# A change to a kernel

A Trainium2 kernel in Tile. Each change is traced through the code before it is run; then its result is given, and at the end why.

## The inputs

From the reference program:

~~~python
D_MODEL = 1024
BATCH = 1
SEQ = 256
DEPTH = 2
N_MIXERS = 2
D_FF = 2816
HG_HEADS = 8
HG_KEY = D_MODEL // HG_HEADS
HG_VAL = D_MODEL // HG_HEADS
HG_CHUNK = 64
FOX_HEADS = 16
FOX_HEAD_DIM = D_MODEL // FOX_HEADS
Q_BLOCK = 128
N_HG_LAYERS = (DEPTH + 1) // 2
N_FOX_LAYERS = DEPTH // 2
EPS = 1e-6
MASK_VALUE = -1e30
MIN_GATE = 1e-30
N_A_LAYERS = DEPTH // 2
N_B_LAYERS = DEPTH - N_A_LAYERS
CONV_WIDTH = 3
N_HEADS = 16
N_KV_GROUPS = 4
HEADS_PER_GROUP = N_HEADS // N_KV_GROUPS
HEAD_DIM = D_MODEL // N_HEADS
N_BRANCH = 3
CMP_BLOCK = 32
CMP_STRIDE = 16
CMP_HIDDEN = 2 * HEAD_DIM
SLC_BLOCK = 64
N_SELECT = 16
WINDOW = 512
N_BUCKETS = 32
MAX_EXACT = N_BUCKETS // 2
MAX_DISTANCE = 4096
NEG = -1e30
BIG = 1e30
_drawn_inputs = setup_inputs
def setup_inputs(seed=0):
    out = dict(first_inputs(seed))
    for name, value in second_inputs(seed + 1).items():
        if name != "x":
            out[name + "_2"] = value
    return out
def setup_inputs(seed=0):
    import zlib
    import numpy as np
    out = dict(_drawn_inputs(seed))
    spreads = {}
    factors = {'fox_q_norm_g': 5.418,
     'fox_k_norm_g': 6.003,
     'ffn1_norm_2': 5.656,
     'ffn2_norm_2': 8.0,
     'attn_q_norm_2': 8.0,
     'kv_norm_2': 8.0,
     'k_norm_2': 8.0,
     'cmp_pe_k_2': 8.0,
     'cmp_pe_v_2': 27.456,
     'rel_bias_2': 4.354}
    for name, (base, spread) in spreads.items():
        noise = np.random.default_rng([zlib.crc32(name.encode()), seed]).standard_normal(out[name].shape)
        drawn = base * np.exp(spread * noise) if base else spread * noise
        out[name] = __import__('jax').numpy.asarray(drawn.astype(out[name].dtype))
    for name, factor in factors.items():
        out[name] = (out[name] * factor).astype(out[name].dtype)
    return out
~~~

## The kernel

This version passes the check below. Parts that the changes do not touch are left out, as marked.

~~~python
import math
from contextlib import ExitStack
import concourse.bass as bass
import concourse.tile as tile
from concourse import mybir
from concourse._compat import with_exitstack
F32 = mybir.dt.float32
F32R = mybir.dt.float32r
U32 = mybir.dt.uint32
I32 = mybir.dt.int32
AF = mybir.ActivationFunctionType
ALU = mybir.AluOpType
AX = mybir.AxisListType
PSUM = bass.MemoryType.PSUM
DRAM = bass.MemoryType.DRAM
D = 1024
T = 256
FF = 2816
NU = FF // 256
EPS = 1e-6
FAR = 1e30
LEVELS = (1, 2, 4, 8, 16, 32, 64)
PHASES = (
# ... lines 24 to 37 left out
NSITE = 13
V_G = 0
V_LB = V_G + NSITE * 8
V_QN = V_LB + 8
V_KN = V_QN + 1
V_AQN = V_KN + 1
V_K2N = V_AQN + 1
V_CONV = V_K2N + 3
V_PE = V_CONV + 24
NV = V_PE + 32
R_GN = 0
R_BF = R_GN + 128
NR = R_BF + 16
C_ID = 0
C_ONE = 128
C_TRI = 256
C_FAR = 384
C_VALID = 512
NC_ = 514
def positions():
    return [(2 * (c // 4) + half) * 4 + c % 4 for c in range(8) for half in range(2)]
# ... lines 59 to 61 left out
    def block(i):
        return range(256 * i, 256 * i + 256)
    def heads(j):
        return [h * 64 + d for h in pos[4 * j:4 * j + 4] for d in range(64)]
# ... lines 66 to 99 left out
class Builder:
    def __init__(self, ctx, tc, a, out, phases):
# ... lines 102 to 104 left out
        def pool(name, bufs=1, **kw):
            return ctx.enter_context(tc.tile_pool(name=name, bufs=bufs, **kw))
# ... lines 107 to 125 left out
    def width(self, i):
        return 1024 if len(self.pieces[i][3]) < 256 else 2048
    def load(self, parts=1):
        i = self.dma_i
        if i >= self.n:
            return
        w = self.width(i)
        r = self.wraw.tile([128, 2048], F32, name="wr", tag="wr")
        self.raw[i] = r
        self.dma_i += 1
        for q in range(parts):
            s = slice(w // parts * q, w // parts * (q + 1))
            self.nc.sync.dma_start(r[:, s], self.a["W"][i, :, s])
            yield
    def prep(self):
        i = self.prep_i
        nc = self.nc
        if self.part == 0:
            self.hl[i] = (
                self.whl.tile([128, 2048], F32R, name="wh", tag="wh"),
                self.whl.tile([128, 2048], F32R, name="wl", tag="wl"),
# ... lines 147 to 150 left out
        nc.scalar.copy(h[:, s], r[:, s])
        eng = nc.gpsimd if self.part in self.pool_parts else nc.vector
        eng.tensor_tensor(l[:, s], r[:, s], h[:, s].bitcast(F32), op=ALU.subtract)
        self.part += 1
# ... lines 155 to 160 left out
    def get(self):
        i = self.use_i
        while self.prep_i <= i:
            self.prep()
        self.use_i += 1
        return self.hl.pop(i)
    def done(self, k=1):
        self.done_i += k
    def pump(self):
        if self.t >= self.next_prep:
            if not self.hold and self.prep_i < self.n and self.prep_i < self.done_i + 4 and self.prep_i <= self.use_i + 2:
                self.prep()
            self.next_prep = self.t + 950.0
    def step(self):
        task = min(self.bg, key=lambda q: q[1])
        try:
            task[1] = self.t + next(task[0])
        except StopIteration:
            self.bg.remove(task)
    def tick(self):
        self.pump()
        while self.bg and min(q[1] for q in self.bg) <= self.t:
            self.step()
    def spawn(self, gen, after=0.0):
        task = [gen, self.t + after]
        self.bg.append(task)
        return task
    def finish(self, *tasks):
        while any(q in self.bg for q in tasks):
            self.t = max(self.t, min(q[1] for q in self.bg))
            self.pump()
            self.step()
    def await_(self, *tasks):
        while any(q in self.bg for q in tasks):
            yield 300.0
    def bank(self, ring, dtype=F32):
        ring = tuple(ring)
        k = self.ring_at.get(ring, 0)
        self.ring_at[ring] = (k + 1) % len(ring)
        b = ring[k]
        return self.psum.tile([128, 512], dtype, name=f"b{b}", tag=f"b{b}")
    def comp(self, ring):
        return [i for i in range(8) if i not in ring]
    def mm(self, out, lhsT, rhs, start=True, stop=True, cost=0.0):
        self.nc.tensor.matmul(out, lhsT, rhs, start=start, stop=stop, skip_group_check=True)
        self.t += cost
    def transpose(self, out, in_):
        n = in_.shape[0]
        self.nc.tensor.transpose(out, in_, self.c("ID")[:n, :n])
        self.t += 109.0
    def c(self, name):
        at = {"ID": C_ID, "ONE": C_ONE, "TRI": C_TRI, "FAR": C_FAR}[name]
        return self.consts[:, at:at + 128]
    def mm_w(self, out, w, k, s, start, stop, xs):
        h, l = w
        xh, xl = xs
        self.mm(out, h[:, k, s], xh[:, k], start, False, 109.0)
        self.mm(out, h[:, k, s], xl[:, k], False, False, 109.0)
        self.mm(out, l[:, k, s], xh[:, k], False, stop, 109.0)
    def mm_x(self, out, w, k, j, start, stop, xs):
        h, l = w
        xh, xl = xs
        s = slice(128 * j, 128 * j + 128)
        self.mm(out, xh[:, k, s], h[:, k], start, False, 109.0)
        self.mm(out, xh[:, k, s], l[:, k], False, False, 109.0)
        self.mm(out, xl[:, k, s], h[:, k], False, stop, 109.0)
    def proj(self, kinds, xs, outer=False, stats=None):
# ... lines 228 to 232 left out
        def one(i, c, k):
            o = banks[i][:, 256 * c:256 * c + 256]
            start = k == 0 and (c == 0 or not outer)
            if kinds[i] == "w":
                self.mm_w(o, ws[i], k, slice(128 * c, 128 * c + 128), start, k == 7, xs)
            else:
                self.mm_x(o, ws[i], k, c, start, k == 7, xs)
            self.tick()
        if outer:
# ... lines 242 to 248 left out
            self.done(len(kinds))
        else:
            for i in range(len(kinds)):
                for c in range(2):
# ... lines 253 to 256 left out
    def mini(self, n, xs, ring=None):
# ... lines 258 to 265 left out
        zT = self.sm.tile([128, 256], F32, name="zT", tag="dg", bufs=1)
        nc.scalar.copy(zT[:n], b[:n, :256])
        def turn(ring):
            b2 = self.bank(ring)
            for j in range(2):
                self.transpose(b2[:, n * j:n * j + n], zT[:n, 128 * j:128 * j + 128])
            return b2
# ... lines 273 to 286 left out
    def begin_site(self, site):
        pl = self.kvx if site == 9 and self.kvx else self.act
        self.site = site
        self.xs = (
            pl.tile([128, 8, 256], F32R, name="xh", tag="xh", bufs=1),
            pl.tile([128, 8, 256], F32R, name="xl", tag="xl", bufs=1),
        )
        self.ssum = self.sm.tile([128, 512], F32, name="ssum", tag="ssum", bufs=1)
    def split_hi(self, d, site, xs):
        g = self.vec[:, V_G + 8 * site + d:V_G + 8 * site + d + 1]
        self.nc.scalar.activation(xs[0][:, d], self.x[:, d], AF.Copy, scale=g)
    def split_lo(self, d, site, xs):
        g = self.vec[:, V_G + 8 * site + d:V_G + 8 * site + d + 1]
        self.nc.vector.scalar_tensor_tensor(
            xs[1][:, d], self.x[:, d], g, xs[0][:, d].bitcast(F32), op0=ALU.mult, op1=ALU.subtract)
    def enter(self, i):
# ... lines 303 to 305 left out
        for e in ([i - 1] if i else []) + ([3] if i == 3 else []):
            sq = self.ssum if e == 0 else self.sm.tile([128, 512], F32, name="sq", tag="sq", bufs=2)
# ... lines 308 to 310 left out
            elif e:
                nc.gpsimd.tensor_tensor(self.ssum, self.ssum, sq, op=ALU.add)
        late = list(range(2 * i - 2, 2 * i)) if i else []
        if i == 3:
            late += [6, 7]
        for d in late:
            self.split_lo(d, self.site, self.xs)
    def leave(self, acc, factor, nxt):
# ... lines 319 to 321 left out
        def done(i):
            x = self.x[:, 2 * i:2 * i + 2].rearrange("p d t -> p (d t)")
            nc.vector.scalar_tensor_tensor(x, acc[i], factor, x, op0=ALU.mult, op1=ALU.add)
            if nxt is not None:
                self.enter(i)
            else:
                nc.sync.dma_start(
                    self.out[256 * i:256 * i + 256, :].rearrange("(d p) t -> p d t", p=128), self.x[:, 2 * i:2 * i + 2])
        return done
    def rsqrt(self, src, n, out, tag, f, eps=None):
        nc = self.nc
        h = self.sm.tile([128, f], F32, name="rs_h", tag=tag + "h")
        t = self.sm.tile([128, f], F32, name="rs_t", tag=tag + "t")
        if eps:
            view, half = eps
            nc.vector.scalar_tensor_tensor(view(h), view(src), 0.5 / n, half, op0=ALU.mult, op1=ALU.add)
        else:
            nc.vector.tensor_scalar(h, src, 0.5 / n, 0.5 * EPS, op0=ALU.mult, op1=ALU.add)
        nc.vector.tensor_scalar(out.bitcast(I32), h.bitcast(I32), -0.5, float(0x5F3759DF - 0x400000), op0=ALU.mult, op1=ALU.add)
# ... lines 341 to 345 left out
    def stats(self, spread, ring=None):
# ... lines 347 to 353 left out
        self.rn = self.sm.tile([128, 2], F32, name="rn", tag="rn", bufs=2)
        h = self.rsqrt(b[:, 0:2], D, self.rn, "st", 2)
        if not spread or self.site == 9:
            self.eps2 = self.sm.tile([128, 8], F32, name="eps2", tag="eps2")
            nc.vector.tensor_scalar(
                self.eps2.rearrange("p (j h) -> p j h", j=2), h[:, :, None].to_broadcast([128, 2, 4]), EPS, None, op0=ALU.mult)
        if spread:
            dg = self.sm.tile([128, 2, 128], F32, name="dg", tag="dg", bufs=1)
# ... lines 362 to 364 left out
    def spread(self):
        b, dg = self.spread_in
        nc = self.nc
        for j in range(2):
            self.mm(b[:, 256 + 128 * j:384 + 128 * j], self.c("ONE"), dg[:, j], cost=218.0)
        self.rb = self.sm.tile([128, 256], F32, name="rb", tag="rb", bufs=1)
        nc.scalar.copy(self.rb, b[:, 256:512])
    def rb2(self):
        return self.rb[:, None, :].to_broadcast([128, 2, 256])
    def ffn(self, nxt):
        nc, tc = self.nc, self.tc
        P, A = self.P, self.comp(self.P)
        xs = self.xs
        with tc.tile_pool(name="ffn", bufs=2, reuse_waits="tile") as pl:
            acc = None
            prev = None
            for u in range(NU):
                if u == 0 and self.site != 10:
                    banks = self.proj("ww", xs, outer=True, stats=lambda: self.stats(True))
                    self.spread()
                else:
                    banks = self.proj("w", xs)
                g1 = pl.tile([128, 2, 256], F32, name="g1", tag="g1")
                nc.vector.tensor_tensor(g1, banks[0].rearrange("p (c t) -> p c t", c=2), self.rb2(), op=ALU.mult)
                sg = pl.tile([128, 2, 256], F32, name="sg", tag="sg")
# ... lines 390 to 393 left out
                av = pl.tile([128, 2, 256], F32, name="av", tag="av")
                nc.vector.tensor_tensor(av, banks[1].rearrange("p (c t) -> p c t", c=2), sg, op=ALU.mult)
                ah = pl.tile([128, 2, 256], F32R, name="ah", tag="ah")
                al = pl.tile([128, 2, 256], F32R, name="al", tag="al")
# ... lines 398 to 407 left out
    def out_mixer(self, zs, nxt, ring=None):
        ring = ring or self.P
        acc = [self.bank(ring) for _ in range(4)]
        for j in range(4):
            z = zs(j)
            done = self.leave(acc, 1.0, nxt) if j == 3 else None
            self.proj_out(acc, j, j == 0, j == 3, z, done)
        self.P = self.comp(ring)
    def to_feature(self, pl, zn, ring):
        nc = self.nc
        b = self.bank(ring)
        for c in range(2):
            for j in range(2):
                self.transpose(b[:, 256 * c + 128 * j:256 * c + 128 * j + 128], zn[:, j, 128 * c:128 * c + 128])
        zh = pl.tile([128, 2, 256], F32R, name="zh", tag="zh", bufs=4)
        zl = pl.tile([128, 2, 256], F32R, name="zl", tag="zl", bufs=4)
        bb = b.rearrange("p (c t) -> p c t", c=2)
        nc.scalar.copy(zh, bb)
        nc.vector.tensor_tensor(zl, bb, zh.bitcast(F32), op=ALU.subtract)
        return zh, zl
    def hg(self, nxt):
        nc, tc = self.nc, self.tc
        xs = self.xs
        P, B = self.P, self.comp(self.P)
        with tc.tile_pool(name="hg", bufs=2, reuse_waits="tile") as pl:
            masks = pl.tile([128, 576], F32, name="masks", tag="masks", bufs=1)
# ... lines 434 to 436 left out
            scs = [pl.tile([128, 6, 128], F32, name=f"sc{i}", tag=f"sc{i}", bufs=1) for i in range(2)]
            for s in scs:
                nc.gpsimd.memset(s, 0.0)
            on = pl.tile([128, 2, 1024], F32, name="on", tag="on", bufs=1)
            pace = (3600.0, 3600.0, 3600.0, 3000.0)
            tiles = [(j, h) for j in range(2) for h in range(2)]
            def levels(p, qs, kk, ff, v):
# ... lines 444 to 450 left out
                for m in LEVELS[:-1]:
                    f = pl.tile([128, 2, 128 // m], F32, name=f"f{m}", tag=f"f{m}", bufs=2)
# ... lines 453 to 493 left out
                sq = pl.tile([128, 4, 128], F32, name="osq", tag="osq", bufs=1)
                ss = pl.tile([128, 4], F32, name="oss", tag="oss")
                for g in range(4):
                    nc.scalar.activation(sq[:, g], o[:, 128 * g:128 * g + 128], AF.Square, accum_out=ss[:, g:g + 1])
                rs = pl.tile([128, 4], F32, name="ors", tag="ors")
# ... lines 499 to 505 left out
            def gated(p, gs, zs):
                yield from self.await_(tasks[p])
                nc.gpsimd.tensor_tensor(gs, gs, on[:, :, 256 * p:256 * p + 256], op=ALU.mult)
                yield 3000.0
                zs[p] = self.to_feature(pl, gs, B)
            tasks = []
            for p in range(4):
                if p == 0:
                    bq, bz = self.proj("ww", xs, outer=True, stats=lambda: self.stats(True))
                    self.spread()
                else:
                    (bq,) = self.proj("w", xs)
                q1 = pl.tile([128, 2, 256], F32, name="q1", tag="q1", bufs=1)
# ... lines 519 to 521 left out
                qs = pl.tile([128, 2, 256], F32, name="qs", tag="qs")
# ... lines 523 to 526 left out
                z1 = pl.tile([128, 2, 256], F32, name="z1", tag="z1", bufs=1)
                nc.vector.tensor_tensor(z1, bz.rearrange("p (c t) -> p c t", c=2), self.rb2(), op=ALU.mult)
                ff = pl.tile([128, 2, 256], F32, name="ff", tag="ff")
                kk = pl.tile([128, 2, 256], F32, name="kk", tag="kk")
# ... lines 531 to 538 left out
                v = pl.tile([128, 2, 256], F32, name="v", tag="v")
# ... lines 540 to 544 left out
            for p in range(4):
                (bg,) = self.proj("x", xs)
                gs = pl.tile([128, 2, 256], F32, name="gs", tag="gs", bufs=3)
# ... lines 548 to 553 left out
            def z(j):
                self.finish(zt[j])
                return zs[j]
            self.out_mixer(z, nxt)
    def nat_heads(self, pl, banks, tags, stag="nsq"):
        nc = self.nc
        n = len(banks)
        ss = pl.tile([128, 8 * n], F32, name="nss", tag="nss")
        rs = pl.tile([128, 8 * n], F32, name="nrs", tag="nrs")
        for i, b in enumerate(banks):
            sq = pl.tile([128, 8, 64], F32, name="nsq", tag=stag, bufs=1)
            nc.scalar.activation(sq, b.rearrange("p (g d) -> p g d", d=64), AF.Square)
            nc.vector.tensor_reduce(ss[:, 8 * i:8 * i + 8], sq, AX.X, ALU.add)
        def view(a):
            return a.rearrange("p (i q) -> p i q", q=8)
# ... lines 569 to 571 left out
        for i, b in enumerate(banks):
            qn = pl.tile([128, 2, 256], F32, name="qn", tag=tags[i])
# ... lines 574 to 579 left out
    def turn(self, qn, ring):
        b = self.bank(ring)
        for c in range(2):
            for j in range(2):
                self.transpose(b[:, 256 * c + 128 * j:256 * c + 128 * j + 128], qn[:, j, 128 * c:128 * c + 128])
        return b.rearrange("p (c t) -> p c t", c=2)
    def fox(self, nxt):
        nc, tc = self.nc, self.tc
        xs = self.xs
        P, B = self.P, self.comp(self.P)
        O, X = P[3:], B
        PA, PB, PC = 5500.0, 2200.0, 7500.0
        self.ring_at[tuple(P)] = self.ring_at[tuple(P[:3])] = 0
        with tc.tile_pool(name="fox", bufs=2, reuse_waits="tile") as pl:
            kzs = [pl.tile([128, 2, 2, 256], F32, name=f"kz{i}", tag=f"kz{i}", bufs=1) for i in range(2)]
# ... lines 595 to 597 left out
            on = pl.tile([128, 2, 1024], F32, name="on", tag="on", bufs=1)
            ct = pl.tile([128, 2, 16], F32, name="ct", tag="ct", bufs=1)
            cd = self.dram.tile([16, 256], F32, name="cd", tag="cd")
            qg = pl.tile([128, 1], F32, name="qg", tag="qg", bufs=1)
            nc.vector.tensor_scalar(qg, self.vec[:, V_QN:V_QN + 1], -0.125, None, op0=ALU.mult)
            def forget(turn):
                yield 1000.0
                b2 = turn(X)
                y = pl.tile([128, 2, 16], F32, name="y", tag="fy", bufs=1)
                e = pl.tile([128, 2, 16], F32, name="e", tag="fe", bufs=1)
                u = pl.tile([128, 2, 16], F32, name="u", tag="fu", bufs=1)
                r = pl.tile([128, 2, 16], F32, name="r", tag="fr", bufs=1)
# ... lines 610 to 630 left out
                cn = pl.tile([16, 256], F32, name="cn", tag="nsq", bufs=1)
# ... lines 632 to 635 left out
            def bias(j):
                if j > 1:
                    yield from self.await_(tasks[j - 2])
                bc = bcs[j] = pl.tile([128, 4, 3, 128], F32, name="bc", tag="bc")
# ... lines 640 to 650 left out
            def group(j, qn, kn, v):
# ... lines 652 to 655 left out
                qT = pl.tile([128, 2, 256], F32, name="qT", tag="qT")
# ... lines 657 to 662 left out
                for half in range(2):
                    s = slice(64 * half, 64 * half + 64)
                    nc.scalar.activation(kz[s, :, half], b[s], AF.Copy, scale=self.vec[s, V_KN:V_KN + 1])
                yield 2500.0 if j else 10000.0
                yield from self.await_(bts[j], *tasks[max(j - 1, 0):j])
                bc = bcs[j]
                sums = pl.tile([128, 2, 4], F32, name="sums", tag="sums")
# ... lines 670 to 675 left out
                rs = pl.tile([128, 2, 4], F32, name="rs", tag="rs")
# ... lines 677 to 682 left out
            def pair(j, c, qT, kz, bc, v, sums, ob):
# ... lines 684 to 687 left out
                p1 = pl.tile([128, 2, 256], F32, name="p1", tag="p1")
                p0 = pl.tile([128, 2, 128], F32, name="p0", tag="p0")
                mx = pl.tile([128, 2, 2], F32, name="mx", tag="mx")
# ... lines 691 to 703 left out
                pT = pl.tile([128, 2, 384], F32, name="pT", tag="pT", bufs=2)
# ... lines 705 to 719 left out
            def gated(j, gs, zs):
                while len(exped) < 8:
                    yield 300.0
                nc.scalar.activation(gs, gs, AF.Sigmoid)
                yield from self.await_(tasks[j])
                nc.vector.tensor_tensor(gs, gs, on[:, :, 256 * j:256 * j + 256], op=ALU.mult)
                yield 2000.0
                zs[j] = self.to_feature(pl, gs, X)
            tasks = []
            for j in range(4):
                if j == 0:
# ... lines 731 to 733 left out
                    ftask = self.spawn(forget(turn))
                else:
                    (qn,) = self.nat_heads(pl, self.proj("x", xs), ("qn",))
                    self.P = P[:3]
# ... lines 738 to 741 left out
                v = pl.tile([128, 2, 256], F32, name="v", tag="v")
# ... lines 743 to 746 left out
            for j in range(4):
                (bg,) = self.proj("x", xs)
                gs = pl.tile([128, 2, 256], F32, name="gs", tag=("qn", "kn")[j % 2])
# ... lines 750 to 752 left out
            def z(j):
                self.finish(zt[j])
                return zs[j]
# ... lines 756 to 758 left out
    def conv(self, nxt):
        nc, tc = self.nc, self.tc
        xs = self.xs
        with tc.tile_pool(name="conv", bufs=2, reuse_waits="tile") as pl:
            us = [pl.tile([128, 2, 258], F32, name=f"u{i}", tag=f"u{i}", bufs=1) for i in range(2)]
# ... lines 764 to 766 left out
            for p in range(4):
                if p == 0:
                    bb, bc = self.proj("ww", xs, outer=True, stats=lambda: self.stats(True))
                    self.spread()
                else:
                    (bb,) = self.proj("w", xs)
                b1 = pl.tile([128, 2, 256], F32, name="b1", tag="b1")
                c1 = pl.tile([128, 2, 256], F32, name="c1", tag="c1")
                v1 = pl.tile([128, 2, 256], F32, name="v1", tag="v1")
# ... lines 776 to 783 left out
                y = pl.tile([128, 2, 256], F32, name="y", tag="y")
# ... lines 785 to 790 left out
                zh = pl.tile([128, 2, 256], F32R, name="zh", tag="zh", bufs=4)
                zl = pl.tile([128, 2, 256], F32R, name="zl", tag="zl", bufs=4)
# ... lines 793 to 796 left out
    def tables(self, pl):
        nc = self.nc
        oh = pl.tile([33, 864], F32, name="oh", tag="oh")
        rb = pl.tile([33, 16], F32, name="rbx", tag="rbx")
        t1 = pl.tile([16, 384], F32, name="t1", tag="t1")
        t2 = pl.tile([120, 4, 16], F32, name="t2", tag="t2")
# ... lines 803 to 820 left out
    def kv(self, nxt):
        nc, tc = self.nc, self.tc
        kp = self.kvp
        self.kz = kp.tile([128, 2, 2, 2, 256], F32, name="kz", tag="kz")
        self.vv = kp.tile([128, 2, 2, 256], F32, name="vv", tag="vv")
        self.kcz = kp.tile([128, 2, 2, 16], F32, name="kcz", tag="kcz")
        self.vcz = kp.tile([128, 2, 256], F32, name="vcz", tag="vcz")
        self.bcmp = kp.tile([128, 23, 16], F32, name="bcmp", tag="bcmp")
# ... lines 829 to 833 left out
        P, B = self.P, self.comp(self.P)
        with tc.tile_pool(name="kv", bufs=1, reuse_waits="tile") as pl:
            w1 = {}
            w2 = pl.tile([128, 2, 64], F32, name="w2", tag="w2")
            nc.gpsimd.dma_start(w2, self.a["CW2"])
            for i in range(2):
                w1[i] = pl.tile([128, 16, 128], F32, name="w1", tag=f"w1{i}")
                nc.gpsimd.dma_start(w1[i], self.a["CW1"][i].rearrange("p (l n) -> p l n", l=16))
            def compress(raws):
                raw2 = []
                for i in range(2):
                    r2 = pl.tile([128, 4, 256], F32, name="r2", tag=f"r2{i}")
# ... lines 846 to 852 left out
                for i in range(2):
                    blk = pl.tile([128, 16, 4, 15], F32, name="blk", tag="blk")
# ... lines 855 to 865 left out
                    h = pl.tile([128, 60], F32, name="h", tag=f"h{i}")
                    s = pl.tile([128, 60], F32, name="s", tag=f"s{i}")
# ... lines 868 to 876 left out
                    if i == 0:
                        kc = pl.tile([64, 64], F32, name="kc", tag="kc")
                        self.mm(b[0:60, 0:64], s, w2[:, 0], cost=214.0)
                        sq = pl.tile([64, 64], F32, name="csq", tag="csq")
                        ss = pl.tile([128, 1], F32, name="css", tag="css")
                        rs = pl.tile([128, 1], F32, name="crs", tag="crs")
# ... lines 883 to 886 left out
                        kd = pl.tile([64, 2, 64], F32, name="kd", tag="kd")
# ... lines 888 to 896 left out
                    else:
                        sr = pl.tile([128, 2, 4, 32], F32, name="sr", tag="sr")
# ... lines 899 to 908 left out
            def keys(br, kn):
                b = self.turn(kn, B)
                for half in range(2):
                    q = slice(64 * half, 64 * half + 64)
                    nc.scalar.activation(
                        self.kz[q, :, br, half], b[q], AF.Copy, scale=self.vec[q, V_K2N + 1 + br:V_K2N + 2 + br],
                    )
                yield 0.0
# ... lines 917 to 919 left out
            for i, b in enumerate((bk, bv)):
                raw = pl.tile([128, 2, 256], F32, name="raw", tag=f"raw{i}")
# ... lines 922 to 926 left out
            def entry():
                for d in range(0, 8, 2):
                    for e in (d, d + 1):
                        self.split_hi(e, nxt, self.xs2)
                    for e in (d, d + 1):
                        self.split_lo(e, nxt, self.xs2)
                    yield 3000.0
# ... lines 934 to 944 left out
    def begin_site2(self, site):
        ssum = self.ssum
        xs = self.xs
        self.begin_site(site)
        self.xs2, self.xs, self.ssum = self.xs, xs, ssum
    def nsa(self, nxt):
        nc, tc = self.nc, self.tc
        xs = self.xs
        P, B = self.P, self.comp(self.P)
        A, R, O = P[:2], B + [P[2]], P[3:]
        with tc.tile_pool(name="nsa", bufs=1, reuse_waits="tile") as pl:
            qT = pl.tile([128, 8, 256], F32, name="qT", tag="qT")
            pc = pl.tile([128, 2, 8, 32], F32, name="pc", tag="pc")
            pcT = pl.tile([128, 2, 256], F32, name="pcT", tag="pcT")
            oc = pl.tile([128, 8, 2, 128], F32, name="oc", tag="oc")
            gt = pl.tile([128, 2, 48], F32, name="gt", tag="gt")
            qg = pl.tile([128, 1], F32, name="qg", tag="qg")
            nc.gpsimd.memset(pc, 0.0)
            nc.vector.tensor_scalar(qg, self.vec[:, V_AQN:V_AQN + 1], -0.125, None, op0=ALU.mult)
            bts, ps, pTs, zs, qs = {}, {}, {}, {}, []
            def bias(c):
                bts[c] = pl.tile([128, 2, 256], F32, name="bt", tag="bt", bufs=2)
                src = bass.AP(self.td.tensor, self.td.offset + 2 * c * 49152 + 127, [[383, 128], [49152, 2], [1, 256]])
                nc.sync.dma_start(bts[c], src)
            def query(j):
                b = self.turn(qs[j], R)
                nc.scalar.activation(qT[:, 2 * j:2 * j + 2], b, AF.Copy, scale=qg)
            def gates(turn):
                b2 = turn(R)
                for i in range(2):
                    nc.scalar.activation(gt[:, i], b2[:, 48 * i:48 * i + 48], AF.Sigmoid, scale=self.rn[:, i:i + 1])
            def cmp_scores(gp):
                b = self.bank(R)
                for i in range(2):
                    for c in range(4 * gp, 4 * gp + 4):
                        at = 128 * i + 32 * (c - 4 * gp)
                        self.mm(b[:, at:at + 32], qT[:, c, 128 * i:128 * i + 128], self.kcz[:, gp].rearrange("p h n -> p (h n)"), cost=214.0)
                    self.tick()
                hs = slice(8 * gp, 8 * gp + 8)
                mn = pl.tile([128, 2, 8], F32, name="cmx", tag="cmx")
                sm = pl.tile([128, 2, 8], F32, name="csm", tag="csm")
                for i in range(2):
                    pp = pc[:, i, :, 0:15]
                    nc.vector.tensor_tensor(
                        pp, b[:, 128 * i:128 * i + 128].rearrange("p (h n) -> p h n", n=16)[:, :, 0:15],
                        self.bcmp[:, 8 - 8 * i:23 - 8 * i, hs].rearrange("p n h -> p h n"), op=ALU.add)
                    nc.vector.tensor_reduce(mn[:, i], pp, AX.X, ALU.min)
                    nc.vector.tensor_tensor(pp, pp, mn[:, i, :, None].to_broadcast([128, 8, 15]), op=ALU.subtract)
                    nc.scalar.activation(pp, pp, AF.Exp, scale=-1.0)
                for i in range(2):
                    nc.vector.tensor_reduce(sm[:, i], pc[:, i, :, 0:15], AX.X, ALU.add)
                nc.vector.reciprocal(sm, sm)
                nc.vector.tensor_tensor(sm, sm, gt.rearrange("p i (h r) -> p i h r", r=3)[:, :, hs, 0], op=ALU.mult)
                nc.vector.tensor_tensor(sm, sm, self.consts[:, C_VALID:C_VALID + 2, None].to_broadcast([128, 2, 8]), op=ALU.mult)
                for i in range(2):
                    pp = pc[:, i, :, 0:15]
                    nc.vector.tensor_tensor(pp, pp, sm[:, i, :, None].to_broadcast([128, 8, 15]), op=ALU.mult)
            def cmp_turn(gp):
                for j in range(2):
                    b = self.bank(R)
                    for i in range(2):
                        self.transpose(b[:, 128 * i:128 * i + 128], pc[:, i, 4 * j:4 * j + 4].rearrange("p h n -> p (h n)"))
                    nc.scalar.copy(pcT[:, j], b[:, 0:256])
                self.tick()
            def cmp_values(gp):
                for j in range(2):
                    b = self.bank(R)
                    for i in range(2):
                        self.mm(b[:, 256 * i:256 * i + 256], pcT[:, j, 128 * i:128 * i + 128], self.vcz[:, gp], cost=432.0)
                    c = 4 * gp + 2 * j
                    nc.scalar.copy(oc[:, c:c + 2].rearrange("p c i d -> p i c d"), b.rearrange("p (i c d) -> p i c d", i=2, c=2))
                self.tick()
            def scores(c):
                gp, bt = c // 4, bts[c]
                p1 = pl.tile([128, 2, 2, 256], F32, name="p1", tag="p1")
                p0 = pl.tile([128, 2, 2, 128], F32, name="p0", tag="p0")
                mx = pl.tile([128, 2, 2, 2], F32, name="mx", tag="mx", bufs=2)
                sm = pl.tile([128, 2, 2, 2], F32, name="sm", tag="sm", bufs=2)
                for br in range(2):
                    s1 = self.bank(R)
                    self.mm(s1, qT[:, c, 128:256], self.kz[:, gp, br].rearrange("p h s -> p (h s)"), cost=858.0)
                    for h in range(2):
                        nc.vector.tensor_tensor_reduce(
                            p1[:, br, h], s1[:, 256 * h:256 * h + 256], bt[:, h], 1.0, 3e38, ALU.add, ALU.min, mx[:, 1, br, h:h + 1])
                        nc.scalar.activation(
                            p1[:, br, h], p1[:, br, h], AF.Exp, bias=mx[:, 1, br, h:h + 1], scale=-1.0, accum_out=sm[:, 1, br, h:h + 1])
                    self.tick()
                s0 = self.bank(R)
                for br in range(2):
                    self.mm(s0[:, 256 * br:256 * br + 256], qT[:, c, 0:128], self.kz[:, gp, br, :, 0:128], cost=432.0)
                for br in range(2):
                    for h in range(2):
                        at = 256 * br + 128 * h
                        nc.vector.tensor_tensor_reduce(
                            p0[:, br, h], s0[:, at:at + 128], bt[:, h, 128:256], 1.0, 3e38, ALU.add, ALU.min, mx[:, 0, br, h:h + 1])
                        nc.scalar.activation(
                            p0[:, br, h], p0[:, br, h], AF.Exp, bias=mx[:, 0, br, h:h + 1], scale=-1.0, accum_out=sm[:, 0, br, h:h + 1])
                self.tick()
                if c + 2 < 8:
                    bias(c + 2)
                ps[c] = (p1, p0, sm)
            def probs(c):
                p1, p0, sm = ps.pop(c)
                r = pl.tile([128, 2, 2, 2], F32, name="r", tag="r", bufs=2)
                pT = pl.tile([128, 2, 2, 384], F32, name="pT", tag="pT")
                for br in range(2):
                    for h in range(2):
                        b = self.bank(R)
                        self.transpose(b[:, 128:256], p1[:, br, h, 0:128])
                        self.transpose(b[:, 256:384], p1[:, br, h, 128:256])
                        self.transpose(b[:, 0:128], p0[:, br, h])
                        if h:
                            nc.vector.tensor_copy(pT[:, br, h], b[:, 0:384])
                        else:
                            nc.scalar.copy(pT[:, br, h], b[:, 0:384])
                nc.vector.reciprocal(r, sm)
                gg = gt.rearrange("p i (h r) -> p i r h", r=3)[:, :, 1:3, 2 * c:2 * c + 2]
                nc.vector.tensor_tensor(r, r, gg, op=ALU.mult)
                self.tick()
                pTs[c] = (pT, r)
            def values(c):
                gp = c // 4
                pT, r = pTs.pop(c)
                o = self.bank(O)
                for i in range(2):
                    for br in range(2):
                        for h in range(2):
                            at = 256 * i + 128 * br + 64 * h
                            d = slice(64 * (2 * gp + h), 64 * (2 * gp + h) + 64)
                            for kt in range(i + 1):
                                s = pT[:, br, h, 128 * (i + kt):128 * (i + kt) + 128]
                                self.mm(o[:, at:at + 64], s, self.vv[:, kt, br, d], kt == 0, kt == i, cost=214.0)
                        self.tick()
                ob = pl.tile([128, 8, 64], F32, name="ob", tag="ob", bufs=2)
                nc.vector.tensor_tensor(
                    ob, o.rearrange("p (q d) -> p q d", d=64),
                    r.rearrange("p i r h -> p (i r h)")[:, :, None].to_broadcast([128, 8, 64]), op=ALU.mult)
                o4 = ob.rearrange("p (i r h) d -> p i r (h d)", i=2, r=2)
                eng = nc.vector if c == 7 else nc.gpsimd
                for br in range(2):
                    eng.tensor_tensor(oc[:, c], oc[:, c], o4[:, :, br], op=ALU.add)
            def outputs(c):
                if c % 2 == 0:
                    zs[c // 2] = (
                        pl.tile([128, 2, 256], F32R, name="zh", tag="zh", bufs=2),
                        pl.tile([128, 2, 256], F32R, name="zl", tag="zl", bufs=2),
                    )
                zh, zl = zs[c // 2]
                b = self.bank(O)
                for i in range(2):
                    self.transpose(b[:, 128 * i:128 * i + 128], oc[:, c, i])
                nc.scalar.copy(zh[:, c % 2], b[:, 0:256])
                nc.vector.tensor_tensor(zl[:, c % 2], b[:, 0:256], zh[:, c % 2].bitcast(F32), op=ALU.subtract)
            def stream():
                banks = []
                for j in (2, 3):
                    h, l = self.get()
                    w = (h.rearrange("p (k n) -> p k n", k=8), l.rearrange("p (k n) -> p k n", k=8))
                    b = self.bank(A)
                    for i in range(4):
                        c = i // 2
                        for k in range(4 * (i % 2), 4 * (i % 2) + 4):
                            self.mm_x(b[:, 256 * c:256 * c + 256], w, k, c, k == 0, k == 7, xs)
                            self.tick()
                        if i < 3:
                            yield
                    self.done()
                    banks.append(b)
                    if j == 3:
                        qs.extend(self.nat_heads(pl, banks, ("qa", "qb")))
                    yield
                acc = {}
                done = self.leave(acc, 1.0, nxt)
                for j in range(4):
                    h, l = self.get()
                    w = (h.rearrange("p (k n) -> p k n", k=2), l.rearrange("p (k n) -> p k n", k=2))
                    self.hold = j == 3
                    for i in range(4):
                        acc[i] = self.bank(A)
                        for d in (2 * i, 2 * i + 1):
                            o = acc[i][:, 256 * (d % 2):256 * (d % 2) + 256]
                            for k in range(2):
                                self.mm_w(o, w, k, slice(128 * d, 128 * d + 128), k == 0 and d % 2 == 0, k == 1, zs[j])
                                self.tick()
                        if j == 3:
                            done(i)
                        else:
                            x = self.x[:, 2 * i:2 * i + 2].rearrange("p d t -> p (d t)")
                            nc.vector.tensor_tensor(x, acc[i], x, op=ALU.add)
                        if i == 3:
                            self.done()
                        yield
            bias(0)
            bias(1)
            b0, b1 = self.proj("xx", xs, outer=True, stats=lambda: self.stats(False, R))
            turn = self.mini(48, xs, R)
            qs += self.nat_heads(pl, (b0, b1), ("qa", "qb"))
            self.P = A
            main = stream()
            def fill(n):
                for _ in range(n):
                    next(main, None)
            fill(2)
            gates(turn)
            query(0)
            query(1)
            scores(0)
            cmp_scores(0)
            fill(2)
            for c in range(8):
                if c == 3:
                    query(2)
                    query(3)
                probs(c)
                if c:
                    outputs(c - 1)
                if c % 4 == 0:
                    cmp_turn(c // 4)
                if c < 7:
                    scores(c + 1)
                    if c == 3:
                        cmp_scores(1)
                    if c % 4 == 0:
                        cmp_values(c // 4)
                    values(c)
                    fill(2)
            fill(1)
            values(7)
            fill(1)
            outputs(7)
            fill(4)
            self.P = B
    def run(self):
        nc, tc = self.nc, self.tc
        ph = self.phases
        with tc.manual_schedule():
            self.td = self.dram.tile([16, 128, 384], F32, name="td", tag="td")
            self.ud = self.dram.tile([8, 480, 16], F32, name="ud", tag="ud")
            self.x = self.act.tile([128, 8, 256], F32, name="x", tag="x")
            self.vec = self.cst.tile([128, NV], F32, name="vec", tag="vec")
            self.rows = self.cst.tile([128, NR], F32, name="rows", tag="rows")
            self.consts = self.cst.tile([128, NC_], F32, name="consts", tag="consts")
            nc.scalar.dma_start(self.vec, self.a["VEC"])
            nc.scalar.dma_start(self.consts, self.a["C"])
            nc.scalar.dma_start(self.rows, self.a["ROWS"])
            self.lb8 = self.cst.tile([128, 8], F32, name="lb8", tag="lb8")
            self.oml = self.cst.tile([128, 8], F32, name="oml", tag="oml")
            self.begin_site(ph[0][1])
            l0, l1 = self.load(4), self.load(4)
            for i in range(4):
                nc.sync.dma_start(
                    self.x[:, 2 * i:2 * i + 2], self.a["XT"][256 * i:256 * i + 256, :].rearrange("(k p) t -> p k t", p=128))
                next(l0)
                next(l1)
            for q in (l0, l1, self.load(), self.load()):
                for _ in q:
                    pass
            for i in range(4):
                self.enter(i)
            self.lower_bounds()
            kept, kvx = ExitStack(), ExitStack()
            for i, p in enumerate(ph):
                nxt = ph[i + 1][1] if i + 1 < len(ph) else None
                tab = ExitStack()
                if i == min(2, len(ph) - 1):
                    task = self.spawn(self.tables(tab.enter_context(tc.tile_pool(name="tab", bufs=1, side="right", reuse_waits="tile"))))
                else:
                    task = None
                if p[0] == "kv":
                    self.kvp = kept.enter_context(tc.tile_pool(name="kvp", bufs=1, side="right", reuse_waits="tile"))
                if nxt == 9:
                    self.kvx = kvx.enter_context(tc.tile_pool(name="kvx", bufs=1, reuse_waits="tile"))
                getattr(self, p[0])(nxt)
                if task:
                    self.finish(task)
                tab.close()
                if p[0] == "kv":
                    kvx.close()
                if p[0] == "nsa":
                    kept.close()
    def lower_bounds(self):
        nc = self.nc
        lb8, oml = self.lb8, self.oml
        e8 = self.sm.tile([128, 8], F32, name="e8", tag="e8", bufs=1)
        lg = self.vec[:, V_LB:V_LB + 8]
        nc.vector.tensor_tensor(e8, lg, lg, op=ALU.subtract)
        nc.scalar.activation(e8, e8, AF.Exp)
        nc.vector.reciprocal(lb8, e8)
        nc.vector.tensor_tensor(e8, e8, lb8, op=ALU.mult)
        nc.vector.tensor_tensor(lb8, e8, e8, op=ALU.subtract)
        nc.vector.tensor_scalar(oml, lb8, -1.0, 1.0, op0=ALU.mult, op1=ALU.add)
_NAMES = ("W", "XT", "VEC", "ROWS", "C", "M", "OH", "REL", "CW1", "CW2")
@with_exitstack
def tile_net(ctx: ExitStack, tc: tile.TileContext, a, out: bass.AP, phases=PHASES):
    Builder(ctx, tc, a, out, phases).run()
def pack(inputs, phases=PHASES):
    import numpy as np
    i = {k: np.asarray(v) for k, v in inputs.items()}
    pieces = plan(phases)
    w = np.zeros((len(pieces), 128, 2048), np.float32)
    for n, (name, at, kind, idx) in enumerate(pieces):
        m = i[name][at]
        if kind == "in":
            cols = m[:, list(idx)]
            if len(idx) < 256:
                wide = np.zeros((D, 128), np.float32)
                wide[:, :len(idx)] = cols
                w[n, :, :1024] = wide.reshape(8, 128, 128).transpose(1, 0, 2).reshape(128, 1024)
            else:
                w[n] = cols.reshape(8, 128, 256).transpose(1, 0, 2).reshape(128, 2048)
        else:
            w[n] = m[list(idx), :].reshape(2, 128, 1024).transpose(1, 0, 2).reshape(128, 2048)
    gains = [
        i["norm_g"][0, 0], i["norm_g"][0, 1], i["norm_g"][0, 2], i["norm_g"][1, 0], i["norm_g"][1, 1], i["norm_g"][1, 2],
        i["ffn1_norm_2"][0], i["mix_norm_2"][0], i["ffn2_norm_2"][0], i["kv_norm_2"],
        i["ffn1_norm_2"][1], i["mix_norm_2"][1], i["ffn2_norm_2"][1],
    ]
    vec = np.zeros((128, NV), np.float32)
    for s, g in enumerate(gains):
        vec[:, V_G + 8 * s:V_G + 8 * s + 8] = g.reshape(8, 128).T
    vec[:, V_LB:V_LB + 8] = i["hg_lb_logits"][0].reshape(8, 128).T
    vec[:, V_QN] = np.tile(i["fox_q_norm_g"][0], 2)
    vec[:, V_KN] = np.tile(i["fox_k_norm_g"][0], 2)
    vec[:, V_AQN] = np.tile(i["attn_q_norm_2"][0], 2)
    for b in range(3):
        vec[:, V_K2N + b] = np.tile(i["k_norm_2"][b], 2)
    for t in range(3):
        vec[:, V_CONV + 8 * t:V_CONV + 8 * t + 8] = i["conv_w_2"][0, t].reshape(8, 128).T
    for n, name in enumerate(("cmp_pe_k_2", "cmp_pe_v_2")):
        vec[:, V_PE + 16 * n:V_PE + 16 * n + 16] = i[name].reshape(16, 128).T
    rows = np.zeros((128, NR), np.float32)
    rows[:, R_GN:R_GN + 128] = i["hg_out_norm_g"][0]
    rows[:, R_BF:R_BF + 16] = i["fox_b_f"][0]
    p = np.arange(128)
    c = np.zeros((128, NC_), np.float32)
    c[:, C_ID:C_ID + 128] = np.eye(128)
    c[:, C_ONE:C_ONE + 128] = 1.0
    c[:, C_TRI:C_TRI + 128] = p[:, None] <= p[None, :]
    c[:, C_FAR:C_FAR + 128] = np.where(p[None, :] <= p[:, None], 0.0, FAR)
    c[:, C_VALID] = p >= 31
    c[:, C_VALID + 1] = 1.0
    m = [np.eye(128)]
    for lv in LEVELS:
        right = p[(p // lv) % 2 == 1]
        m.append(p[:, None] // lv + 1 == right[None, :] // lv)
    m = np.concatenate(m, 1).astype(np.float32)
    def bucket(rel):
        n = np.maximum(rel, 0)
        big = 16 + (np.log(np.maximum(n, 1) / 16) / math.log(4096 / 16) * 16 + 1e-6).astype(np.int64)
        return np.where(n < 16, n, np.minimum(big, 31))
    rel_t = 255 - np.arange(384)
    r16, cc = np.meshgrid(np.arange(16), np.arange(30), indexing="ij")
    rel_c = (r16 - 31 - 16 * (cc - 15)).reshape(-1)
    rel = np.concatenate([rel_t, rel_c])
    oh = np.zeros((33, 864), np.float32)
    oh[np.where(rel >= 0, bucket(rel), 32), np.arange(864)] = 1.0
    return {
        "W": w, "XT": np.ascontiguousarray(i["x"][0].T), "VEC": vec, "ROWS": rows, "C": c, "M": m, "OH": oh,
        "REL": np.ascontiguousarray(i["rel_bias_2"][:, positions()]),
        "CW1": np.stack([i[n].reshape(16, 128, 128).transpose(1, 0, 2).reshape(128, 2048) for n in ("cmp_w1_k_2", "cmp_w1_v_2")]),
        "CW2": np.ascontiguousarray(np.stack([i["cmp_w2_k_2"], i["cmp_w2_v_2"]], 1)),
    }
def kernel(**inputs):
    import numpy as _np
    import concourse.bacc as _bacc
    import concourse.tile as _tile
    from concourse import mybir as _mybir
    from concourse.bass_utils import run_bass_kernel_spmd as _run
    nc = _bacc.Bacc("TRN2", target_bir_lowering=False, num_devices=1)
    packed = pack(inputs)
    arrays, args = {}, {}
    for name in _NAMES:
        a = _np.ascontiguousarray(packed[name])
        arrays[f"in_{name}_dram"] = a
        args[name] = nc.dram_tensor(f"in_{name}_dram", a.shape, _mybir.dt.from_np(a.dtype), kind="ExternalInput").ap()
    out = nc.dram_tensor("out_0_dram", (D, T), F32, kind="ExternalOutput").ap()
    with _tile.TileContext(nc) as tc:
        tile_net(tc, args, out)
    r = _run(nc, [arrays], core_ids=[0])
    return _np.ascontiguousarray(r.results[0]["out_0_dram"].T)[None]
~~~

## The check

Each version is built for the chip and then run in the instruction-level simulator with its race detector on. The run must end, and the outputs must be finite and agree with the reference within bounds. A version can fail by a data race, a semaphore race, a deadlock, NaN or inf, wrong values, a read of memory that it has not written, or a refusal by the build. The simulator fills memory that was never written with NaN and refuses most reads of bytes that still belong to an earlier tile. Tile gives a tile its slot at its first write; tiles of one tag take their slots in the order in which the code first writes them, while other ready work may be reordered; a deadlock over slots is found when the kernel is built.

## Change 1, to the kernel above

~~~diff
--- before.py
+++ after.py
@@ -1144,12 +1144,12 @@
             def fill(n):
                 for _ in range(n):
                     next(main, None)
-            fill(2)
             gates(turn)
+            fill(4)
             query(0)
             query(1)
+            cmp_scores(0)
             scores(0)
-            cmp_scores(0)
             fill(2)
             for c in range(8):
                 if c == 3:
@@ -1167,7 +1167,7 @@
                     if c % 4 == 0:
                         cmp_values(c // 4)
                     values(c)
-                    fill(2)
+                    fill(1 if c in (0, 3) else 2)
             fill(1)
             values(7)
             fill(1)
~~~

### Trace

1. The diff, in order.
 - Hunk 1: `fill(2)` before `gates(turn)` goes. `fill(4)` comes after `gates(turn)` and before `query(0)`. It touches the A banks, the weight pieces and the generator `main`.
 - Same hunk: `cmp_scores(0)` moves ahead of `scores(0)`. It touches R banks, `pc`, `cmx`, `csm`, and reads `qT`, `gt`.
 - Hunk 2: `fill(2)` in the loop becomes `fill(1 if c in (0, 3) else 2)`. This alters how many `main` steps have been taken at each trip.

2. Moving `gates(turn)`. It takes a bank with `turn(R)`, and reads `self.rn` from `stats`. The body of `mini` is partly left out; its printed `turn` reads `zT`, written by `nc.scalar.copy(zT[:n], b[:n, :256])` before the return. `gt` is written in `gates` and first read in `cmp_scores`. Gates still precede it, so nothing is missing there.

3. `cmp_scores(0)` first. It reads `qT[:, c, ...]` for c = 0..3. `query(j)` writes `qT[:, 2*j:2*j+2]`, so `query(0)` and `query(1)` cover 0..3, both issued earlier. `pc` was memset. `self.kcz` and `self.bcmp` come from the earlier phase. The two calls share only the R ring, whose banks are taken in code order. `scores(0)` makes `p1`, `p0`, read later by `probs(0)`. Each operand has its writer in front.

4. Steps of `stream()`, one per `next`. For j = 2: i = 0, 1, 2 each yield (`if i < 3: yield`), and i = 3 runs on to the final `yield`, which makes four steps. For j = 3, four more, with `qs.extend(self.nat_heads(...))` in step 8. Then output j = 0 takes steps 9-12, j = 1 takes 13-16, j = 2 takes 17-20, j = 3 takes 21-24.

5. Does `fill(4)` before the queries reuse `qa`/`qb` too early? Those tags have one buffer, and the second pair is made only in step 8. At `fill(4)` only steps 1-4 run, and the second fill reaches 6, after `query(0)` and `query(1)` have read the first pair. That order holds.

6. What do the output steps need? Step 9 runs `self.mm_w(o, w, k, slice(...), k == 0 and d % 2 == 0, k == 1, zs[j])` with k = 0 and 1. `mm_w` reads `xh[:, k]` and `xl[:, k]`, so both halves of `zs[0]` are read. `outputs(c)` writes only `zh[:, c % 2]` and `zl[:, c % 2]`: half 0 from `outputs(0)`, half 1 from `outputs(1)`. In the loop `outputs(c - 1)` runs at trip c, so half 1 is written at trip 2.

7. Count for the old code: 2 + 2 = 4 before the loop; 6 after c = 0; 8 after c = 1; 10 after c = 2. Step 9 falls at trip 2, after `outputs(1)`.

8. Count for the changed code: 4 + 2 = 6 before the loop. Trip 0 has `fill(1)`: 7. Trip 1 has `fill(2)`: steps 8 and 9. So step 9 is traced at the end of trip 1, after `probs(1)`, `outputs(0)`, `scores(2)`, `values(1)`. `zs[0]` exists as a key, so Python raises nothing, yet `zh[:, 1]` and `zl[:, 1]` have no writer in front. Could a dependency delay the matmul until `outputs(1)`? That write comes later in the program, so it is ordered after the read, not before it. Each half of these tiles is 256 fp32 elements per partition, and nothing else writes them: they are the first `zh`/`zl` tiles of this pool.

9. The other boundaries. `query(2)` and `query(3)` at trip 3 need four entries in `qs`, present after step 8. Totals go on: 11 after c = 2, 12 after c = 3, 14 after c = 4; step 13 follows `outputs(3)` at trip 4. 16 after c = 5, 18 after c = 6; step 17 follows `outputs(5)` at trip 6. The tail gives 19, 20, then `outputs(7)`, then 24. Step 21 finds `zs[3]` complete. Only the trip 1 boundary is broken.

10. Weighing. The trip 1 fault is independent of schedule: the matmuls of step 9 with k = 1 read half 1 of `zs[0]` before any write. NaN or stale values downstream would be a later sign of the same read. Since the simulator tracks unwritten bytes and bytes of earlier tiles, the forecast is that the version fails first as a read of memory never written.

Verdict before the run: it reads memory that it has not written, or goes out of bounds (chance of passing: 3 in 100).

### Result

The version read memory that it had not written, or went out of bounds.

~~~text
RuntimeError: Attempt to read data for sbuf tensor zh_21551 (id: 1734) accessed memory that's potentially conflicting with
  - p1_10020 (line 688, id: 833)
  - h_18523 (line 866, id: 1487)
  - s_18524 (line 867, 
~~~

## Trying a fix

Step 8 found this fault: `zh_21551` is `zs[0]`'s `zh`, whose unwritten half still carries bytes of `p1_10020` (line 688), `h_18523` (866) and `s_18524` (867), where the message is cut. The total must stay at 8 after trip 1; the single step belongs there, not at trip 3.

~~~diff
--- before.py
+++ after.py
@@ -1168,5 +1168,5 @@
                         cmp_values(c // 4)
                     values(c)
-                    fill(1 if c in (0, 3) else 2)
+                    fill(1 if c in (0, 1) else 2)
             fill(1)
             values(7)
~~~

Totals after trips 0 to 6 become 7, 8, 10, 12, 14, 16, 18. Step 9 now follows `outputs(1)`, 13 follows `outputs(3)` and 17 follows `outputs(5)`; the tail still reaches 24. Each two-buffer `zh`/`zl` slot has its last reader traced before its next writer. From trip 1 the totals equal the passing kernel's. The remaining risk is the earlier bank and weight order under the moved `gates` and `fill(4)`, which looks sound. Chance of passing: 93 in 100.

The patched version passed the check.

The run confirms the cure: the patched version passed, though it was not run on a chip. The patch moves one single step from trip 3 to trip 1 and adds no other order. It gives up the one-step trip 3 and part of the change's early lead, which is gone by the end of trip 1. The moved `gates(turn)` and `cmp_scores(0)` passed only together with it.

## Why change 1 failed

The rule, for these matmuls and for most reads, is that every byte of a tile that an instruction reads must be written earlier in program order; it comes from the check, and the order comes from the code. Before the change, the running totals of `fill` kept the reads of `zs[0]` behind both of its writers: eight steps after trip 1, so the first output step came at trip 2, after `outputs(1)`.

On a chip (not run) the matmuls would add products of leftover bytes into the residual: wrong values, by the code's own order.

The trace in hindsight. The forecast of the failure was right. Step 8 decided it, with step 6 supplying which half is written when; the counts of steps 7 to 9 recompute.

Step 10 is loose in one place: "a read of memory never written". The message reports bytes that conflict with earlier tiles; it was this tile's half 1 that had no write yet. Step 3 says too much with "share only the R ring": both calls also read `qT`, which neither writes, so nothing turns on it.

The result settles that the fault was caught as a read rather than as wrong values. Step 2 rested partly on left-out lines of `mini`; the patched version keeps the moved `gates(turn)` and passed, so that move caused no failure there. The trace named no second fault, and the run of the patched version showed none.

To carry over. When a change retimes a generator by altering how many steps are taken before a loop or in its trips, recount the cumulative steps and check that the first consuming step comes after every part of the tile it reads has been written, not merely after the tile has been created.
